# A change to a kernel

A Trainium2 kernel in Tile for eight cores. Each change is traced through the code before it is run; then its result is given, and at the end why.

## The reference

~~~python
import math
import jax, jax.numpy as jnp
from jax import lax
import numpy as np
D_MODEL = 1024
BATCH = 1
SEQ = 2048
DEPTH = 1
EXPAND = 2
D_INNER = EXPAND * D_MODEL
D_SB = D_INNER // 2
D_SSD = D_INNER - D_SB
SB_HEAD_DIM = 64
SB_HEADS = D_SB // SB_HEAD_DIM
SB_BLOCK = 128
SSD_HEAD_DIM = 64
SSD_HEADS = D_SSD // SSD_HEAD_DIM
SSD_GROUPS = 2
SSD_STATE = 128
SSD_CHUNK = 128
CONV_W = 4
CONV_DIM = D_SSD + 2 * SSD_GROUPS * SSD_STATE
D_IN_PROJ = 4 * D_SB + D_SSD + CONV_DIM + SSD_HEADS
EPS = 1e-6
kernel_name = "hymba_stickbreaking_ssd_layer"
def rmsnorm(x, w):
    xf = x.astype(jnp.float32)
    y = xf * lax.rsqrt(jnp.mean(xf * xf, axis=-1, keepdims=True) + EPS)
    return (y * w.astype(jnp.float32)).astype(x.dtype)
def causal_depthwise_conv(u, w, b):
    l = u.shape[1]
    up = jnp.pad(u, ((0, 0), (CONV_W - 1, 0), (0, 0)))
    out = b
    for i in range(CONV_W):
        out = out + up[:, i:i + l] * w[i]
    return out
def stick_breaking_attention(q, k, v):
    b, l, h, d = q.shape
    nb = l // SB_BLOCK
    scale = 1.0 / math.sqrt(d)
    qb = q.astype(jnp.float32).reshape(b, nb, SB_BLOCK, h, d).transpose(1, 0, 2, 3, 4)
    kf = k.astype(jnp.float32)
    vf = v.astype(jnp.float32)
    key_pos = jnp.arange(l)
    def block(args):
        qi, i = args
        z = jnp.einsum('bqhd,bkhd->bhqk', qi, kf) * scale
        q_pos = i * SB_BLOCK + jnp.arange(SB_BLOCK)
        mask = key_pos[None, :] < q_pos[:, None]
        log_keep = jnp.where(mask, jax.nn.log_sigmoid(-z), 0.0)
        rest = lax.cumsum(log_keep, axis=3, reverse=True) - log_keep
        w = jnp.where(mask, jnp.exp(jax.nn.log_sigmoid(z) + rest), 0.0)
        return jnp.einsum('bhqk,bkhd->bqhd', w, vf)
    o = lax.map(block, (qb, jnp.arange(nb)))
    return o.transpose(1, 0, 2, 3, 4).reshape(b, l, h, d)
def ssd_chunked(xh, dt, a, Bm, Cm):
    b, l, h, p = xh.shape
    g, n = Bm.shape[2], Bm.shape[3]
    hpg = h // g
    c = l // SSD_CHUNK
    Q = SSD_CHUNK
    x = (xh.astype(jnp.float32) * dt[..., None]).reshape(b, c, Q, g, hpg, p)
    dA = (dt * a).reshape(b, c, Q, g, hpg).transpose(0, 1, 3, 4, 2)
    Bc = Bm.astype(jnp.float32).reshape(b, c, Q, g, n)
    Cc = Cm.astype(jnp.float32).reshape(b, c, Q, g, n)
    a_cs = jnp.cumsum(dA, axis=-1)
    seg = a_cs[..., :, None] - a_cs[..., None, :]
    tri = jnp.tril(jnp.ones((Q, Q), dtype=bool))
    Lmat = jnp.exp(jnp.where(tri, seg, -jnp.inf))
    cb = jnp.einsum('bctgn,bcsgn->bcgts', Cc, Bc)
    wts = cb[:, :, :, None] * Lmat
    y_diag = jnp.einsum('bcgkts,bcsgkp->bctgkp', wts, x)
    decay_to_end = jnp.exp(a_cs[..., -1:] - a_cs)
    states = jnp.einsum('bcsgn,bcgks,bcsgkp->bcgkpn', Bc, decay_to_end, x)
    chunk_decay = jnp.exp(a_cs[..., -1])
    def step(carry, inp):
        st, dec = inp
        return carry * dec[..., None, None] + st, carry
    init = jnp.zeros((b, g, hpg, p, n), jnp.float32)
    _, states_in = lax.scan(step, init, (jnp.moveaxis(states, 1, 0), jnp.moveaxis(chunk_decay, 1, 0)))
    states_in = jnp.moveaxis(states_in, 0, 1)
    y_off = jnp.einsum('bctgn,bcgkpn,bcgkt->bctgkp', Cc, states_in, jnp.exp(a_cs))
    return (y_diag + y_off).reshape(b, l, h, p)
def hybrid_layer(x, norm_w, w_in, q_norm_w, k_norm_w, conv_w, conv_b, dt_bias,
                 A_log, D_skip, sb_norm_w, ssd_norm_w, w_out):
    b, l, _ = x.shape
    hn = rmsnorm(x, norm_w)
    proj = hn @ w_in
    i1 = D_SB; i2 = 2 * D_SB; i3 = 3 * D_SB; i4 = 4 * D_SB
    i5 = i4 + D_SSD; i6 = i5 + CONV_DIM
    q, k, v, z_sb, z_ssd, xBC, dt_raw = jnp.split(proj, [i1, i2, i3, i4, i5, i6], axis=-1)
    q = rmsnorm(q.reshape(b, l, SB_HEADS, SB_HEAD_DIM), q_norm_w)
    k = rmsnorm(k.reshape(b, l, SB_HEADS, SB_HEAD_DIM), k_norm_w)
    v = v.reshape(b, l, SB_HEADS, SB_HEAD_DIM)
    o_sb = stick_breaking_attention(q, k, v).reshape(b, l, D_SB).astype(x.dtype)
    y_sb = rmsnorm(o_sb * jax.nn.silu(z_sb), sb_norm_w)
    xBC = jax.nn.silu(causal_depthwise_conv(xBC, conv_w, conv_b))
    xs, Bm, Cm = jnp.split(xBC, [D_SSD, D_SSD + SSD_GROUPS * SSD_STATE], axis=-1)
    xs = xs.reshape(b, l, SSD_HEADS, SSD_HEAD_DIM)
    dt = jax.nn.softplus(dt_raw.astype(jnp.float32) + dt_bias.astype(jnp.float32))
    a = -jnp.exp(A_log.astype(jnp.float32))
    y = ssd_chunked(xs, dt, a,
                    Bm.reshape(b, l, SSD_GROUPS, SSD_STATE),
                    Cm.reshape(b, l, SSD_GROUPS, SSD_STATE))
    y = y + D_skip.astype(jnp.float32)[:, None] * xs.astype(jnp.float32)
    y = y.reshape(b, l, D_SSD).astype(x.dtype)
    y_ssd = rmsnorm(y * jax.nn.silu(z_ssd), ssd_norm_w)
    mixed = jnp.concatenate([y_sb, y_ssd], axis=-1)
    return x + mixed @ w_out
def setup_float32(seed: int = 0) -> dict:
    key = jax.random.key(0)
    ks = jax.random.split(key, 14)
    f32 = jnp.float32
    x = jax.random.normal(ks[0], (BATCH, SEQ, D_MODEL), f32)
    norm_w = 1.0 + 0.02 * jax.random.normal(ks[1], (DEPTH, D_MODEL), f32)
    w_in = jax.random.normal(ks[2], (DEPTH, D_MODEL, D_IN_PROJ), f32) * D_MODEL ** -0.5
    q_norm_w = 1.0 + 0.02 * jax.random.normal(ks[3], (DEPTH, SB_HEAD_DIM), f32)
    k_norm_w = 1.0 + 0.02 * jax.random.normal(ks[4], (DEPTH, SB_HEAD_DIM), f32)
    conv_w = jax.random.normal(ks[5], (DEPTH, CONV_W, CONV_DIM), f32) * CONV_W ** -0.5
    conv_b = 0.01 * jax.random.normal(ks[6], (DEPTH, CONV_DIM), f32)
    u = jax.random.uniform(ks[7], (DEPTH, SSD_HEADS), f32)
    dt0 = jnp.exp(u * (math.log(0.1) - math.log(0.001)) + math.log(0.001))
    dt_bias = dt0 + jnp.log(-jnp.expm1(-dt0))
    A_log = jnp.log(jax.random.uniform(ks[8], (DEPTH, SSD_HEADS), f32, minval=1.0, maxval=16.0))
    D_skip = 1.0 + 0.02 * jax.random.normal(ks[9], (DEPTH, SSD_HEADS), f32)
    sb_norm_w = 1.0 + 0.02 * jax.random.normal(ks[10], (DEPTH, D_SB), f32)
    ssd_norm_w = 1.0 + 0.02 * jax.random.normal(ks[11], (DEPTH, D_SSD), f32)
    w_out = jax.random.normal(ks[12], (DEPTH, D_INNER, D_MODEL), f32) * D_INNER ** -0.5
    return {"x": x, "norm_w": norm_w, "w_in": w_in, "q_norm_w": q_norm_w,
            "k_norm_w": k_norm_w, "conv_w": conv_w, "conv_b": conv_b,
            "dt_bias": dt_bias, "A_log": A_log, "D_skip": D_skip,
            "sb_norm_w": sb_norm_w, "ssd_norm_w": ssd_norm_w, "w_out": w_out}
def reference_float32(x, norm_w, w_in, q_norm_w, k_norm_w, conv_w, conv_b, dt_bias,
              A_log, D_skip, sb_norm_w, ssd_norm_w, w_out):
    for layer in range(DEPTH):
        x = hybrid_layer(x, norm_w[layer], w_in[layer], q_norm_w[layer], k_norm_w[layer],
                         conv_w[layer], conv_b[layer], dt_bias[layer], A_log[layer],
                         D_skip[layer], sb_norm_w[layer], ssd_norm_w[layer], w_out[layer])
    return x
_drawn_inputs = setup_float32
def setup_float32(seed=0):
    import zlib
    import numpy as np
    out = dict(_drawn_inputs(seed))
    spreads = {}
    factors = {'q_norm_w': 8.0,
     'k_norm_w': 8.0,
     'conv_b': 7.279,
     'D_skip': 7.032,
     'sb_norm_w': 5.843,
     'ssd_norm_w': 5.686}
    for name, (base, spread) in spreads.items():
        noise = np.random.default_rng([zlib.crc32(name.encode()), seed]).standard_normal(out[name].shape)
        drawn = base * np.exp(spread * noise) if base else spread * noise
        out[name] = __import__('jax').numpy.asarray(drawn.astype(out[name].dtype))
    for name, factor in factors.items():
        out[name] = (out[name] * factor).astype(out[name].dtype)
    return out
def setup_inputs():
    return {k: jnp.asarray(v).astype(jnp.bfloat16) for k, v in setup_float32(0).items()}
def reference(**inputs):
    out = reference_float32(**{k: v.astype(jnp.float32) for k, v in inputs.items()})
    return jax.tree.map(lambda v: v.astype(jnp.bfloat16), out)
~~~

## The kernel

This version passes the check below. Parts that the changes do not touch are left out, as marked.

~~~python
from concourse import bass, mybir
F32 = mybir.dt.float32
BF = mybir.dt.bfloat16
AF = mybir.ActivationFunctionType
ALU = mybir.AluOpType
AX = mybir.AxisListType
EPS = 1e-6
NEG = -29952.0
def input_shard_spec():
    return {}
def hi16(ap):
    names = " ".join("abcd"[i] for i in range(len(ap.shape) - 2))
    v = ap.bitcast(BF)
    return v.rearrange(f"p {names} (f two) -> p {names} f two", two=2)[..., 1]
def kernel(tc, ins, outs):
    nc = tc.nc
    x, w_in, w_out, out = ins["x"], ins["w_in"], ins["w_out"], outs[0]
    PS = bass.MemoryType.PSUM
    groups = [list(range(8))]
    pid = nc.sync.partition_id()
    pid_act = nc.scalar.partition_id()
    from contextlib import ExitStack
    es = ExitStack()
    with es, nc.allow_non_contiguous_dma(reason="small parameter loads"):
        cst = es.enter_context(tc.tile_pool(name="cst", bufs=1))
        per = es.enter_context(tc.tile_pool(name="per", bufs=1))
        ps = es.enter_context(tc.tile_pool(name="ps", bufs=1, space=PS))
        spp = es.enter_context(tc.tile_pool(name="spp", bufs=1))
        lat = spp
        def k2(name, shape, dt=F32):
            return spp.tile(shape, dt, name=name, tag="k2", bufs=7)
        def mmt(name, dt=F32, tag="mm", bufs=2):
            return ps.tile([128, 512 if dt == F32 else 1024], dt, name=name, tag=tag, bufs=bufs)
        st = per.tile([128, 2, 2, 1024], BF, name="st", tag="st", bufs=1)
        xo = st[:, 0]
        nc.sync.dma_start(out=xo[:, 0, :], in_=x[0, bass.ds(pid * 128, 128), :])
        nc.scalar.dma_start(out=xo[:, 1, :], in_=x[0, bass.ds(pid_act * 128 + 1024, 128), :])
        ident = cst.tile([128, 128], BF, name="ident")
        nc.gpsimd.memset(ident[:], 0.0)
        nc.gpsimd.affine_select(out=ident[:], in_=ident[:], compare_op=ALU.not_equal, fill=1.0, base=0, pattern=[[-1, 128]], channel_multiplier=1)
        mhalf = cst.tile([128, 8], F32, name="mhalf")
        nc.vector.memset(mhalf[:], -0.5)
        nw = cst.tile([128, 8], BF, name="nw")
# ... lines 44 to 51 stand in the diff
        for s in range(3):
            wload(W1[:, :, s * 128:(s + 1) * 128], pid * 128 + s * 1024)
# ... lines 54 to 60 stand in the diff
            nc.gpsimd.tensor_tensor(out=dst, in0=dst, in1=mhalf[:, 0:n], op=ALU.pow)
        def late_loads(behind):
            ld = []
            for h in range(2):
                ld.append(nc.sync.dma_start(out=qkw[h * 64:h * 64 + 64, 0:1], in_=ins["q_norm_w"][0, :].rearrange("(p o) -> p o", o=1)))
                ld.append(nc.sync.dma_start(out=qkw[h * 64:h * 64 + 64, 1:2], in_=ins["k_norm_w"][0, :].rearrange("(p o) -> p o", o=1)))
# ... lines 67 to 77 stand in the diff
            ld.append(nc.sync.dma_start(out=onw[:, 8:16], in_=ins["ssd_norm_w"][0, :].rearrange("(k p) -> p k", p=128)))
            for i in ld:
                tc.add_manual_dep(i.ins, behind.ins.name, mybir.DependencyInfo(mybir.DependencyClass.Sync, mybir.DependencyReason.DATA), reason="behind the all-gather")
        hT = [per.tile([128, 8, 8, 128], BF, name=f"hT{p}", tag="big", bufs=2) for p in range(2)]
        hown = [st[:, 1, p, :].rearrange("p (k t) -> p k t", k=8) for p in range(2)]
        for p in range(2):
            ssx = cst.tile([128, 1], F32, name=f"ssx{p}")
            hn = k2("hn", [128, 1024], BF)
            nc.scalar.activation(hn[:], xo[:, p, :], AF.Square, accum_out=ssx[:])
            rx = cst.tile([128, 1], F32, name=f"rx{p}")
            rsq(rx[:], ssx[:], 1.0 / 1024, 1)
            nc.vector.tensor_scalar(out=hn[:], in0=xo[:, p, :], scalar1=rx[:], scalar2=None, op0=ALU.mult)
            tpp = mmt("tpx", BF)
            for k in range(8):
                nc.tensor.transpose(tpp[:, k * 128:(k + 1) * 128], hn[:, k * 128:(k + 1) * 128], ident[:])
            hw = nc.vector.tensor_tensor(out=hown[p], in0=tpp[:].rearrange("p (k t) -> p k t", k=8),
                                         in1=nw[:].unsqueeze(2).to_broadcast([128, 8, 128]), op=ALU.mult)
            with tc.collective(replica_groups=groups, shared_outs=[hT[p][:]], sems=1) as cc:
                (rs,) = cc.sems
                inc = cc.remote_dma_broadcast_einops(hT[p][:].rearrange("p r k t -> p r (k t)"), st[:, 1, p, :], remote_sem=rs, repeat="R p f -> S p R f")
                cc.wait_inc(rs, inc, acquire=[hT[p][:]])
        def h_tile(T, k):
            return hT[T // 8][:, T % 8, k, :]
        late_loads(hw)
        ones = cst.tile([128, 128], BF, name="ones")
        nc.vector.memset(ones[:], 1.0)
        nones = cst.tile([128, 128], BF, name="nones")
        nc.vector.memset(nones[:], -1.0)
        ntri = cst.tile([128, 128], BF, name="ntri")
        nc.gpsimd.affine_select(out=ntri[:], in_=nones[:], compare_op=ALU.is_gt, fill=0.0, base=0, pattern=[[-1, 128]], channel_multiplier=1)
        zero = cst.tile([128, 128], BF, name="zero")
        nc.vector.memset(zero[:], 0.0)
        sbmask = cst.tile([128, 128], BF, name="sbmask")
        nc.gpsimd.affine_select(out=sbmask[:], in_=zero[:], compare_op=ALU.is_gt, fill=NEG, base=0, pattern=[[1, 128]], channel_multiplier=-1)
        sdmask = cst.tile([128, 128], BF, name="sdmask")
        nc.gpsimd.affine_select(out=sdmask[:], in_=zero[:], compare_op=ALU.is_ge, fill=NEG, base=0, pattern=[[1, 128]], channel_multiplier=-1)
        onesf = cst.tile([128, 128], F32, name="onesf")
        nc.vector.memset(onesf[:], 1.0)
        triuf = cst.tile([128, 128], F32, name="triuf")
        nc.gpsimd.affine_select(out=triuf[:], in_=onesf[:], compare_op=ALU.is_ge, fill=0.0, base=0, pattern=[[1, 128]], channel_multiplier=-1)
        triu = cst.tile([128, 128], BF, name="triu")
        nc.vector.tensor_copy(triu[:], triuf[:])
        qz = [per.tile([128, 2048], BF, name=f"qz{h}") for h in range(2)]
        for h in range(2):
            nc.vector.memset(qz[h][64 - 64 * h:128 - 64 * h, :], 0.0)
        kT = per.tile([128, 2048], BF, name="kT")
        v = per.tile([128, 16, 128], BF, name="v")
        dtr = per.tile([128, 16, 2], F32, name="dtr")
        wqk = cst.tile([128, 1], F32, name="wqk")
        nc.vector.tensor_scalar(out=wqk[:], in0=qkw[:, 0:1], scalar1=qkw[:, 1:2], scalar2=0.125, op0=ALU.mult, op1=ALU.mult)
        def proj_qkv(T):
            acc = mmt("pqkv")
            for k in range(8):
                nc.tensor.matmul(acc[:, 0:386], lhsT=h_tile(T, k), rhs=W1[:, k, :], start=(k == 0), stop=(k == 7))
            rs_ = k2("raw", [128, 2, 4, 64])
            raw, sq = rs_[:, 0], rs_[:, 1]
            rf = raw.rearrange("p a b -> p (a b)")
            nc.scalar.copy(rf, acc[:, 0:256])
            nc.scalar.copy(v[:, T, :], acc[:, 256:384])
            nc.vector.tensor_tensor(out=dtr[:, T, :], in0=acc[:, 384:386], in1=hp[:, 0, :], op=ALU.add)
            nc.scalar.activation(sq.rearrange("p a b -> p (a b)"), rf, AF.Square)
            ss = cst.tile([128, 4], F32, name="ssq", tag="ssq", bufs=4)
            nc.vector.tensor_reduce(ss[:], sq, axis=AX.X, op=ALU.add)
            rq = cst.tile([128, 4], F32, name="rq", tag="rq", bufs=4)
            rsq(rq[:], ss[:], 1.0 / 64, 4)
            qn = spp.tile([128, 4, 64], BF, name="qn", tag="qn", bufs=4)
            nc.vector.tensor_tensor(out=qn[:], in0=raw, in1=rq[:].unsqueeze(2).to_broadcast([128, 4, 64]), op=ALU.mult)
            return qn
        def turn_qk(T, qn):
            tq = mmt("tq", BF, tag="tp", bufs=1)
            qf = qn[:].rearrange("p a b -> p (a b)")
            nc.tensor.transpose(tq[:, 0:128], qf[:, 0:128], ident[:])
            nc.tensor.transpose(tq[:, 128:256], qf[:, 128:256], ident[:])
            sl = slice(T * 128, T * 128 + 128)
            for h in range(2):
                hs = slice(64 * h, 64 * h + 64)
# ... lines 154 to 183 stand in the diff
            for k in range(8):
                nc.tensor.matmul(acc[:, 0:256], lhsT=h_tile(T, k), rhs=W2[:, k, :], start=(k == 0), stop=(k == 7))
            nc.vector.tensor_copy(zh[:, T, :], acc[:, 0:256])
        Et = {}
        def alloc_e(Q):
            if Q == 3:
                e3 = per.tile([128, 6, 2048], BF, name="e3", tag="e3", bufs=1)
            for J in range(Q + 1):
                for h in range(2):
                    if J == Q:
                        Et[Q, J, h] = per.tile([128, 1280], BF, name=f"E{Q}{J}{h}", tag="Ed", bufs=4)[:]
                    elif Q == 3:
                        Et[Q, J, h] = e3[:, 2 * J + h, :]
                    else:
                        Et[Q, J, h] = per.tile([128, 2048], BF, name=f"E{Q}{J}{h}", tag="Eo", bufs=4)[:]
        DOFF = [0, 512, 896, 1152]
        def evw(Q, J, h, b):
            if J == Q:
                return Et[Q, J, h][:, DOFF[b]:DOFF[b] + 512 - 128 * b], 128 * b
            return Et[Q, J, h][:, 512 * b:512 * b + 512], 0
        G = {}
        Yd = {}
        class Step:
            def __init__(self, u, Q, j1, h):
                self.u, self.Q, self.j1, self.h = u, Q, j1, h
                self.diag = j1 >= 4 * Q
                self.offs = [max(0, 128 * (j - 4 * Q)) for j in (j1, j1 - 1)]
            def first(self):
                S = spp.tile([128, 1024], F32, name="S", tag="S", bufs=4)
                self.z, self.S = [], []
                at = 0
                Q, h = self.Q, self.h
                for a in range(2):
                    j, off = self.j1 - a, self.offs[a]
                    n = 512 - off
                    z = mmt("z", tag=f"z{self.u % 2}", bufs=2)
                    nc.tensor.matmul(z[:, 0:n], lhsT=kT[:, j * 128:(j + 1) * 128], rhs=qz[h][:, Q * 512 + off:Q * 512 + 512], start=True, stop=True)
                    if self.diag:
                        nc.tensor.matmul(z[:, 0:128], lhsT=ident[:], rhs=sbmask[:], start=False, stop=True, skip_group_check=True)
                    nc.scalar.activation(S[:, at:at + n], z[:, 0:n], AF.Softplus)
                    self.z.append(z)
                    self.S.append(S[:, at:at + n])
                    at += n
                self.out = None
                self.Y = [None, self.S[0]]
                if self.diag:
                    last = self.j1 % 4 == 1
                    if last:
                        self.Y[0] = Yd[Q, h]
                        self.Y[1] = self.grow(Yd[Q, h], self.S[0])
                    if not last or Q > 0:
                        self.out = Yd[Q, h] = self.grow(self.Y[1], self.S[1])
                elif self.j1 > 1:
                    Y = k2("Y", [128, 512])
                    nc.gpsimd.tensor_tensor(out=Y[:], in0=self.S[0], in1=self.S[1], op=ALU.add)
                    self.out = Y[:]
            def grow(self, Y, S):
                n = S.shape[1]
                Y2 = k2("Y", [128, 512])
                nc.gpsimd.tensor_copy(Y2[:, 0:128], S[:, 0:128])
                nc.gpsimd.tensor_tensor(out=Y2[:, 128:n], in0=Y, in1=S[:, 128:n], op=ALU.add)
                return Y2[:, 0:n]
            def second(self):
                for a in range(2):
                    z, S, Y = self.z[a], self.S[a], self.Y[a]
                    n = S.shape[1]
                    nc.tensor.matmul(z[:, 0:n], lhsT=ntri[:], rhs=hi16(S), start=False, stop=True, skip_group_check=True)
# ... lines 251 to 253 left out
                    nc.vector.tensor_tensor(out=evw(self.Q, j // 4, self.h, j % 4)[0], in0=z[:, 0:n], in1=S, op=ALU.subtract)
        def carry(Q, J, Ys):
# ... lines 256 to 259 left out
            if J == 2 * Q:
                G[Q] = cst.tile([128, 6, 8], F32, name=f"R{Q}")
                nc.vector.tensor_copy(G[Q][:, J - 1, :], cs[:, 0:8])
            else:
                nc.vector.tensor_tensor(out=G[Q][:, J - 1, :], in0=cs[:, 0:8], in1=G[Q][:, J, :], op=ALU.add)
        def gates(Q):
            z4 = zh[:, 4 * Q:4 * Q + 4, :]
            nc.scalar.activation(z4, z4, AF.Silu)
        def silu_xbc(i, hf):
            xb = xbc[i][:, 1024 * hf:1024 * hf + 1024]
            nc.scalar.activation(xb, xb, AF.Silu)
        grecv = [[lat.tile([128, 8, 2, 64], BF, name=f"gr{i}{p}") for p in range(2)] for i in range(2)]
        def exchange(i, Q, gsend):
            dst = grecv[i][Q // 2][:, :, Q % 2, :]
            with tc.collective(replica_groups=groups, shared_outs=[dst], sems=1) as cc:
                (rs,) = cc.sems
                inc = cc.remote_dma_broadcast_einops(dst, gsend[:], remote_sem=rs, rearrange="R p S f -> S p R f")
                cc.wait_inc(rs, inc, acquire=[dst])
        def send4(i, g, Q):
            tp = mmt("tg", BF, tag="tp", bufs=1)
            for a in range(4):
                nc.tensor.transpose(tp[:, a * 128:(a + 1) * 128], g[:, a, :], ident[:])
            gsend = lat.tile([128, 8, 64], BF, name="gs", tag="gs", bufs=2)
            nc.vector.tensor_copy(gsend[:].rearrange("p a b -> p (a b)"), tp[:, 0:512])
            exchange(i, Q, gsend)
        oacc, Gq = {}, {}
        def exp_g(Q):
            if Q > 0:
                Gq[Q] = cst.tile([128, 6, 2, 4], F32, name=f"G{Q}")
                nc.scalar.activation(Gq[Q][:, 0:2 * Q].rearrange("p a b c -> p (a b c)"), G[Q][:, 0:2 * Q, :].rearrange("p a b -> p (a b)"), AF.Exp, scale=-1.0)
        def exp_e(Q, J, h):
            E = Et[Q, J, h]
            nc.scalar.activation(E, E, AF.Exp)
        def pv(Q, J, half):
            o = mmt("o")
            ov = o[:].rearrange("p (i h d) -> p i h d", i=4, h=2)
            for i in range(4):
                for h in range(2):
                    bs = [b for b in half if J < Q or b <= i]
                    for n, b in enumerate(bs):
                        e, off = evw(Q, J, h, b)
                        nc.tensor.matmul(ov[:, i, h, :], lhsT=e[:, i * 128 - off:i * 128 - off + 128], rhs=v[:, 4 * J + b, 64 * h:64 * h + 64],
                                         start=(n == 0), stop=(n == len(bs) - 1))
            if J == Q:
                oacc[Q] = lat.tile([128, 4, 2, 64], F32, name="oacc", tag="oacc", bufs=2)
                nc.vector.tensor_copy(oacc[Q][:], ov)
            else:
                acc = oacc[Q]
                tmp = k2("otmp", [128, 4, 2, 64])
                gb = Gq[Q][:, 2 * J + half[0] // 2, :, :].rearrange("p h i -> p i h").unsqueeze(3).to_broadcast([128, 4, 2, 64])
                nc.vector.tensor_tensor(out=tmp[:], in0=ov, in1=gb, op=ALU.mult)
                nc.gpsimd.tensor_tensor(out=acc[:], in0=acc[:], in1=tmp[:], op=ALU.add)
        def pv_list(Q):
            r = [(0.9, lambda: pv(Q, Q, (0, 1, 2, 3)))]
            for J in range(Q - 1, -1, -1):
                for half in ((2, 3), (0, 1)):
                    r.append((0.6, lambda J=J, half=half: pv(Q, J, half)))
            return r
        def attn_end(Q):
            g = lat.tile([128, 4, 128], BF, name="gsb", tag="gb", bufs=1)
            nc.vector.tensor_tensor(out=g[:], in0=oacc[Q][:].rearrange("p i h d -> p i (h d)"), in1=zh[:, 4 * Q:4 * Q + 4, 0:128], op=ALU.mult)
            return lambda: send4(0, g, Q)
        dts = per.tile([128, 32], F32, name="dts")
        ab = cst.tile([128, 2], F32, name="ab")
# ... lines 324 to 331 left out
        diagD = cst.tile([128, 128], BF, name="diagD")
        state = lat.tile([128, 128], F32, name="state")
        fl = lambda t: t[:].rearrange("p a b -> p (a b)")
        nab = cst.tile([128, 2], F32, name="nab")
        def ssd_da():
            nc.vector.tensor_tensor(out=dA[:], in0=dtb, in1=nab[:].unsqueeze(1).to_broadcast([128, 16, 2]), op=ALU.mult)
            nc.vector.tensor_copy(dAh[:], fl(dA))
            nc.vector.tensor_tensor(out=dAl[:], in0=fl(dA), in1=dAh[:], op=ALU.subtract)
        def ssd_setup():
# ... lines 341 to 350 left out
            for h in range(2):
                hsl = slice(64 * h, 64 * h + 64)
                nc.vector.tensor_scalar(out=diagD[:, hsl], in0=ident[:, hsl], scalar1=hp[:, 2, h:h + 1], scalar2=None, op0=ALU.mult)
            nc.vector.memset(state[:], 0.0)
        Lt, wts, xds = {}, {}, {}
        La = [per.tile([128, 4, 2, 2, 128], BF, name=f"L{i}", tag=f"W{1 + 2 * i}", bufs=1) for i in range(0)]
        def ssd_seg(p2):
            c2 = 2 * p2
            if p2 % 4 == 0:
                La.append(per.tile([128, 4, 2, 2, 128], BF, name=f"L{p2 // 4}", tag=("W1", "L1")[p2 // 4], bufs=1))
            ar = mmt("ar")
            for a in range(4):
# ... lines 363 to 366 left out
                nc.tensor.matmul(sl, lhsT=ident[:], rhs=sdmask[:], start=False, stop=True)
# ... lines 368 to 373 left out
        def ssd_a(p2):
            cb = mmt("cb")
            for a in range(2):
                cs = slice((2 * p2 + a) * 128, (2 * p2 + a) * 128 + 128)
                nc.tensor.matmul(cb[:, a * 128:a * 128 + 128], lhsT=xbc[1][:, cs], rhs=xbc[2][:, cs], start=True, stop=True)
# ... lines 379 to 394 left out
            nc.gpsimd.tensor_tensor(out=xde[:], in0=xdt[:], in1=de2, op=ALU.mult)
            wts[p2] = wt, xdt, bt, xde
        gss = {}
        stbs = {}
        def ssd_s(p2):
# ... lines 400 to 404 left out
            for a in range(2):
# ... lines 406 to 409 left out
                if c < 15:
                    for h in range(2):
                        hsl = slice(64 * h, 64 * h + 64)
                        nc.vector.scalar_tensor_tensor(out=state[:, hsl], in0=state[:, hsl], scalar=dec[:, c, h:h + 1], in1=st[:, a * 128 + 64 * h:a * 128 + 64 * h + 64], op0=ALU.mult, op1=ALU.add)
        def ssd_b(p2):
# ... lines 415 to 417 left out
            for a in range(2):
                c = 2 * p2 + a
                cs = slice(c * 128, c * 128 + 128)
                y = yd[:, a * 128:a * 128 + 128]
                nc.tensor.matmul(y, lhsT=xbc[0][:, cs], rhs=diagD[:], start=True, stop=True)
                for h in range(2):
                    nc.tensor.matmul(y[:, 64 * h:64 * h + 64], lhsT=wt[:, a, h, :], rhs=xdt[:, 2 * a + h, :], start=False, stop=True, skip_group_check=True)
                nc.tensor.matmul(yo[:, a * 128:a * 128 + 128], lhsT=xbc[2][:, cs], rhs=stbs[c][:], start=True, stop=True)
# ... lines 426 to 428 left out
            nc.vector.tensor_tensor(out=y1[:], in0=yo.rearrange("p (a d) -> p a d", d=64), in1=ea[:, c2:c2 + 2, :].rearrange("p a b -> p (a b)").unsqueeze(2).to_broadcast([128, 4, 64]), op=ALU.mult)
            nc.vector.tensor_tensor(out=y1f, in0=yd, in1=y1f, op=ALU.add)
            Q, half = divmod(p2, 2)
            if half == 0:
                gss[Q] = lat.tile([128, 4, 128], BF, name="gssd", tag="g", bufs=2)
            g = gss[Q][:, 2 * half:2 * half + 2, :]
            nc.gpsimd.tensor_tensor(out=g, in0=y1f.rearrange("p (a b) -> p a b", a=2), in1=zh[:, c2:c2 + 2, 128:256], op=ALU.mult)
        wo = [None, None]
        onwf = cst.tile([128, 16], F32, name="onwf")
        nc.vector.tensor_copy(onwf[:], onw[:])
        xrs = [None]
        def load_wo():
            xr = per.tile([128, 2, 1024], BF, name="xr", tag="W2", bufs=1)
            xrs[0] = xr
            for Q in range(4):
                nc.sync.dma_start(out=xr[64 * (Q % 2):64 * (Q % 2) + 64, Q // 2, :], in_=x[0, bass.ds(pid * 64 + Q * 512, 64), :])
            for i in range(2):
                wo[i] = per.tile([128, 8, 1024], BF, name=f"wo{i}", tag="big", bufs=2)
            for m in (*range(8, 16), *range(8)):
                w = wo[m // 8][:, m % 8, :]
                nc.sync.dma_start(out=w, in_=w_out[0, m * 128:(m + 1) * 128, :])
        def scale_wo(m):
            w = wo[m // 8][:, m % 8, :]
            if m % 3 == 0:
                nc.scalar.activation(w, w, AF.Copy, scale=onwf[:, m:m + 1])
            elif m % 3 == 1:
                nc.gpsimd.tensor_scalar(out=w, in0=w, scalar1=onwf[:, m:m + 1], scalar2=None, op0=ALU.mult)
            else:
                nc.vector.tensor_scalar(out=w, in0=w, scalar1=onwf[:, m:m + 1], scalar2=None, op0=ALU.mult)
        def rnorm(i, p):
            sq = k2("sqg", [128, 8, 2, 64], BF)
            nc.vector.tensor_tensor(out=sq[:], in0=grecv[i][p][:], in1=grecv[i][p][:], op=ALU.mult)
# ... lines 461 to 463 left out
            ss = cst.tile([128, 1], F32, name=f"ss{i}{p}")
            nc.vector.tensor_copy(ss[:], sp[:, 0:1])
            r = cst.tile([128, 1], F32, name=f"r{i}{p}")
            rsq(r[:], ss[:], 1.0 / 1024, 1)
            return r
        def rnorm_q(Q):
            p, q = divmod(Q, 2)
            hs = slice(64 * q, 64 * q + 64)
            sq = k2("sqq", [128, 8, 64], BF)
            nc.vector.tensor_tensor(out=sq[:], in0=grecv[0][p][:, :, q, :], in1=grecv[0][p][:, :, q, :], op=ALU.mult)
# ... lines 474 to 476 left out
            r = cst.tile([128, 1], F32, name=f"rq{Q}")
            nc.vector.tensor_copy(r[hs, :], sp[hs, 0:1])
            nc.gpsimd.tensor_scalar(out=r[hs, :], in0=r[hs, :], scalar1=1.0 / 1024, scalar2=EPS, op0=ALU.mult, op1=ALU.add)
            nc.gpsimd.tensor_tensor(out=r[hs, :], in0=r[hs, :], in1=mhalf[hs, 0:1], op=ALU.pow)
            return r
        def share(ob, Q0, nq, ns):
            q0 = Q0 % 2
            ofull = per.tile([128, 8, 1024], BF, name="ofull", tag="e3", bufs=1) if Q0 not in shared else shared[Q0]
            shared[Q0] = ofull
            P = slice(64 * q0, 64 * q0 + 64 * nq)
            dst = ofull[P, :, ns]
            with tc.collective(replica_groups=groups, shared_outs=[dst], sems=1) as cc:
                (rs,) = cc.sems
                inc = cc.remote_dma_broadcast_einops(dst, ob[P, ns], remote_sem=rs, repeat="R p f -> S p R f")
                cc.wait_inc(rs, inc, acquire=[dst])
            for q in range(nq):
                Q = Q0 + q
                hs = slice(64 * (q0 + q), 64 * (q0 + q) + 64)
                nc.sync.dma_start(out=out[0, Q * 512:Q * 512 + 512, ns].rearrange("(s t) d -> t s d", t=64), in_=ofull[hs, :, ns])
        shared = {}
        NS = [slice(0, 512), slice(512, 1024)]
        def half_ssd(p):
            r = rnorm(1, p)
            t = per.tile([128, 1024], F32, name=f"ot{p}", tag=("W3", "L1")[p], bufs=1)
            for ns in NS:
# ... lines 502 to 504 left out
                nc.vector.scalar_tensor_tensor(out=t[:, ns], in0=op[:], scalar=r[:], in1=xrs[0][:, p, ns], op0=ALU.mult, op1=ALU.add)
            return t
        def half_sb(p, t):
            r = rnorm(0, p)
            ob = ob_[0][:, p, :]
            for ns in NS:
# ... lines 511 to 513 left out
                nc.vector.scalar_tensor_tensor(out=ob[:, ns], in0=op[:], scalar=r[:], in1=t[:, ns], op0=ALU.mult, op1=ALU.add)
            share(ob, 2 * p, 2, slice(0, 1024))
        def half_sb_q(Q, t, ob):
            p, q = divmod(Q, 2)
            hs = slice(64 * q, 64 * q + 64)
            r = rnorm_q(Q)
            for ns in NS:
                op = mmt("op", tag="mm", bufs=2)
                for s in range(8):
                    nc.tensor.matmul(op[hs, :], lhsT=grecv[0][p][:, s, q, :], rhs=wo[0][:, s, ns], start=(s == 0), stop=(s == 7))
                nc.vector.scalar_tensor_tensor(out=ob[hs, ns], in0=op[hs, :], scalar=r[hs, :], in1=t[hs, ns], op0=ALU.mult, op1=ALU.add)
                share(ob, Q, 1, ns)
        fill = []
        credit = [0.0]
        tq_wait, cv_wait = [], []
        def pull(budget):
            credit[0] += budget
            while fill and credit[0] > 0:
                c, f = fill.pop(0)
                f()
                credit[0] -= c
            credit[0] = min(credit[0], 0.0)
        def drain():
            while fill:
                fill.pop(0)[1]()
            credit[0] = 0.0
        def qkv_piece(T):
            tq_wait.append((T, proj_qkv(T)))
            if len(tq_wait) > 3:
                turn_qk(*tq_wait.pop(0))
        def turn_next():
            if tq_wait:
                turn_qk(*tq_wait.pop(0))
        def xbc_piece(i, q4):
            proj_xbc(i, q4)
            if cv_wait:
                fill.insert(0, (1.05, lambda c=cv_wait.pop(0): conv(*c)))
            cv_wait.append((i, q4))
        u0 = [0]
        STEP = 1.9
        def attend(Q):
            alloc_e(Q)
            steps = []
            for j1 in range(4 * Q + 3, 0, -2):
                for h in range(2):
                    steps.append(Step(u0[0], Q, j1, h))
                    u0[0] += 1
            steps[0].first()
            pend = None
            for u, sp in enumerate(steps):
                pull(STEP)
                if u + 1 < len(steps):
                    steps[u + 1].first()
                sp.second()
                if pend:
                    carry(*pend)
                    pend = None
                J = sp.j1 // 2
                if sp.h == 1 and 0 < J <= 2 * Q:
                    pend = (Q, J, [steps[u - 1].out, sp.out])
            if pend:
                carry(*pend)
        def exps(Q, J):
            for h in range(2):
                exp_e(Q, J, h)
                pull(1.15 if J == Q else 1.8)
        with tc.manual_schedule(engines={mybir.EngineType.PE, mybir.EngineType.Activation}):
            def turns(T1):
                while tq_wait and tq_wait[0][0] <= T1:
                    turn_next()
            def do(c, f):
                fill.append((c, f))
            nc.scalar.activation(ab[:], hp[:, 1, :], AF.Exp)
            nc.vector.tensor_scalar(out=nab[:], in0=ab[:], scalar1=-1.0, scalar2=None, op0=ALU.mult)
            for T in range(7):
                qkv_piece(T)
            for T in range(7, 11):
# ... lines 591 to 623 stand in the diff
                exps(2, J)
                for p2 in range(4 - 2 * J, 6 - 2 * J):
                    ssd_seg(p2)
# ... lines 627 to 656 stand in the diff
                    order.append((0.55, lambda p2=p2: ssd_a(p2)))
                if p2 > 0:
# ... lines 659 to 670 stand in the diff
                for h in range(2):
                    fill += order[:2]
# ... lines 673 to 700 stand in the diff
            exps(1, 1)
            fill.insert(0, pvs.pop(0))
            exps(1, 0)
            fill[0:0] = pvs
            while len(fill) > 1:
                fill.pop(0)[1]()
            attn_end(1)()
            drain()
            half_sb_q(1, ts[0], ob_[0][:, 0, :])
~~~

## The check

Each version is built for the chip and then run in the instruction-level simulator with its race detector on. The run must end, and the outputs must be finite and agree with the reference within bounds. A version can fail by a data race, a semaphore race, a deadlock, NaN or inf, wrong values, a read of memory that it has not written, or a refusal by the build. The simulator fills memory that was never written with NaN and refuses most reads of bytes that still belong to an earlier tile. Tile gives a tile its slot at its first write; tiles of one tag take their slots in the order in which the code first writes them, while other ready work may be reordered; a deadlock over slots is found when the kernel is built.

## Change 1, to the kernel above

~~~diff
--- before.py
+++ after.py
@@ -44,8 +44,8 @@
         nc.sync.dma_start(out=nw[:], in_=ins["norm_w"][0, :].rearrange("(k p) -> p k", p=128))
         W1 = per.tile([128, 8, 386], BF, name="W1", tag="W1", bufs=1)
         W2 = per.tile([128, 8, 256], BF, name="W2", tag="W2", bufs=1)
-        W3 = per.tile([128, 8, 384], BF, name="W3", tag="W3", bufs=1)
-        grp = pid // 4
+        W3 = per.tile([128, 8, 192], BF, name="W3", tag="W3", bufs=1)
+        grp4 = pid // 4 * 4
         def wload(dst, off):
             n = dst.shape[2]
             return nc.sync.dma_start(out=dst, in_=w_in[0, :, bass.ds(off, n)].rearrange("(k p) c -> p k c", p=128))
@@ -54,7 +54,7 @@
         wload(W1[:, :, 384:386], pid * 2 + 6656)
         qkw = cst.tile([128, 2], BF, name="qkw")
         hp = cst.tile([128, 3, 2], BF, name="hp")
-        cw = cst.tile([128, 3, 5], BF, name="cw")
+        cw = cst.tile([128, 2, 5], BF, name="cw")
         onw = cst.tile([128, 16], BF, name="onw")
         def rsq(dst, src, scale, n):
             nc.gpsimd.tensor_scalar(out=dst, in0=src, scalar1=scale, scalar2=EPS, op0=ALU.mult, op1=ALU.add)
@@ -67,11 +67,12 @@
             for i, nm in enumerate(("dt_bias", "A_log", "D_skip")):
                 ld.append(nc.sync.dma_start(out=hp[:, i, :], in_=ins[nm][0:1, bass.ds(pid * 2, 2)].to_broadcast([128, 2])))
             ld.append(wload(W3[:, :, 0:128], pid * 128 + 5120))
-            ld.append(wload(W3[:, :, 128:256], grp * 128 + 6144))
-            ld.append(wload(W3[:, :, 256:384], grp * 128 + 6400))
-            for i, off in enumerate((pid * 128, grp * 128 + 1024, grp * 128 + 1280)):
-                ld.append(nc.sync.dma_start(out=cw[:, i, 0:4], in_=ins["conv_w"][0, :, bass.ds(off, 128)].rearrange("w p -> p w")))
-                ld.append(nc.sync.dma_start(out=cw[:, i, 4:5], in_=ins["conv_b"][0, bass.ds(off, 128)].rearrange("(p o) -> p o", o=1)))
+            ld.append(wload(W3[:, :, 128:160], pid * 32 + 6144))
+            ld.append(wload(W3[:, :, 160:192], pid * 32 + 6400))
+            for i, rows, off in ((0, slice(0, 128), pid * 128), (1, slice(0, 32), pid * 32 + 1024), (1, slice(32, 64), pid * 32 + 1280)):
+                n = rows.stop - rows.start
+                ld.append(nc.sync.dma_start(out=cw[rows, i, 0:4], in_=ins["conv_w"][0, :, bass.ds(off, n)].rearrange("w p -> p w")))
+                ld.append(nc.sync.dma_start(out=cw[rows, i, 4:5], in_=ins["conv_b"][0, bass.ds(off, n)].rearrange("(p o) -> p o", o=1)))
             for s in range(2):
                 ld.append(wload(W2[:, :, s * 128:(s + 1) * 128], pid * 128 + (3 + s) * 1024))
             ld.append(nc.sync.dma_start(out=onw[:, 0:8], in_=ins["sb_norm_w"][0, :].rearrange("(k p) -> p k", p=128)))
@@ -154,30 +155,50 @@
                 nc.vector.tensor_scalar(out=qz[h][hs, sl], in0=tq[hs, 0:128], scalar1=wqk[hs, :], scalar2=None, op0=ALU.mult)
             nc.scalar.copy(kT[:, sl], tq[:, 128:256])
         xbc = [per.tile([128, 2048], BF, name=f"xbc{i}") for i in range(3)]
-        cwf = cst.tile([128, 3, 5], F32, name="cwf")
-        nc.vector.tensor_copy(cwf[:], cw[:])
+        cwf = cst.tile([128, 2, 5], F32, name="cwf")
+        nc.vector.tensor_copy(cwf[:, 0, :], cw[:, 0, :])
+        nc.vector.tensor_copy(cwf[0:64, 1, :], cw[0:64, 1, :])
         dgs = {}
         U = {}
+        NCH = (128, 64)
+        conv_out = [xbc[0][:], None]
         def proj_xbc(i, q4):
+            n = NCH[i]
             if q4 == 0:
                 dgs[i] = spp.tile([128, 4, 128], BF, name="dg", tag="dg", bufs=2)
                 for t in range(4):
-                    nc.vector.tensor_scalar(out=dgs[i][:, t, :], in0=ident[:], scalar1=cwf[:, i, t:t + 1], scalar2=None, op0=ALU.mult)
+                    nc.vector.tensor_scalar(out=dgs[i][0:n, t, 0:n], in0=ident[0:n, 0:n], scalar1=cwf[0:n, i, t:t + 1], scalar2=None, op0=ALU.mult)
+                if i == 1:
+                    bc = per.tile([128, 2048], BF, name="bc", tag="e3", bufs=1)
+                    conv_out[1] = bc[0:64, :]
             acc = mmt("pc")
             for k in range(8):
-                nc.tensor.matmul(acc[:], lhsT=W3[:, k, i * 128:(i + 1) * 128], rhs=hT[q4 // 2][:, 4 * (q4 % 2):4 * (q4 % 2) + 4, k, :], start=(k == 0), stop=(k == 7))
+                nc.tensor.matmul(acc[0:n, :], lhsT=W3[:, k, i * 128:i * 128 + n], rhs=hT[q4 // 2][:, 4 * (q4 % 2):4 * (q4 % 2) + 4, k, :], start=(k == 0), stop=(k == 7))
             u = spp.tile([128, 516], BF, name="U", tag="U", bufs=3)
             if q4 == 0:
-                nc.vector.memset(u[:, 0:3], 0.0)
+                nc.vector.memset(u[0:n, 0:3], 0.0)
             else:
-                nc.vector.tensor_copy(u[:, 0:3], U[i, q4 - 1][:, 512:515])
-            nc.scalar.copy(u[:, 3:515], acc[:])
+                nc.vector.tensor_copy(u[0:n, 0:3], U[i, q4 - 1][0:n, 512:515])
+            nc.scalar.copy(u[0:n, 3:515], acc[0:n, :])
             U[i, q4] = u
         def conv(i, q4):
+            n = NCH[i]
             cv = mmt("cv")
             for t in range(4):
-                nc.tensor.matmul(cv[:], lhsT=dgs[i][:, t, :], rhs=U[i, q4][:, t:t + 512], start=(t == 0), stop=(t == 3))
-            nc.scalar.activation(xbc[i][:, 512 * q4:512 * q4 + 512], cv[:], AF.Identity, bias=cwf[:, i, 4:5])
+                nc.tensor.matmul(cv[0:n, :], lhsT=dgs[i][0:n, t, 0:n], rhs=U[i, q4][0:n, t:t + 512], start=(t == 0), stop=(t == 3))
+            nc.scalar.activation(conv_out[i][:, 512 * q4:512 * q4 + 512], cv[0:n, :], AF.Identity, bias=cwf[0:n, i, 4:5])
+            if (i, q4) == (1, 3):
+                share_bc()
+        bcd = nc.dram_tensor("bc_all", [512, 2048], BF)
+        def share_bc():
+            with tc.collective(replica_groups=groups, shared_outs=[bcd[:, :]], sems=1) as cc:
+                (rs,) = cc.sems
+                inc = cc.remote_dma_broadcast_einops(bcd[:, :], conv_out[1], remote_sem=rs, repeat="R p f -> S (R p) f")
+                cc.wait_inc(rs, inc, acquire=[bcd[:, :]])
+            bv = bcd[:, :].rearrange("(r k p) f -> r k p f", k=2, p=32)
+            for k in range(2):
+                for r in range(4):
+                    nc.sync.dma_start(out=xbc[1 + k][32 * r:32 * r + 32, :], in_=bv[bass.ds(grp4 + r, 1), k, :, :].rearrange("o p f -> (o p) f"))
         zh = per.tile([128, 16, 256], BF, name="zh", tag="st", bufs=1)
         def proj_z(T):
             acc = mmt("pz")
@@ -591,33 +612,31 @@
                 do(1.7, lambda T=T: qkv_piece(T))
             attend(0)
             drain()
-            xb = [(2.1, lambda c=(i, q4): xbc_piece(*c)) for i in range(3) for q4 in range(4)]
+            xb = [(2.1, lambda c=(i, q4): xbc_piece(*c)) for i in (1, 0) for q4 in range(4)]
             for T in range(11, 15):
                 qkv_piece(T)
-            for T in range(3):
-                proj_z(T)
+            fill += xb[0:2]
+            drain()
             turns(11)
             do(1.7, lambda: qkv_piece(15))
-            for T in range(3, 8):
+            fill += xb[2:5]
+            for T in range(8):
                 do(1.06, lambda T=T: proj_z(T))
-                do(0.15, turn_next)
-            fill += xb[:5]
+                if T < 4:
+                    do(0.15, turn_next)
             attend(2)
             while tq_wait:
                 fill.pop(0)[1]()
             nc.scalar.activation(dts[:], dtr[:].rearrange("p a b -> p (a b)"), AF.Softplus)
             ssd_da()
-            for Q in range(2):
-                gates(Q)
-                pull(1.5)
             fill += xb[5:]
+            do(1.05, lambda: conv(*cv_wait.pop(0)))
             exps(0, 0)
             ssd_setup()
             exps(2, 2)
             exp_g(2)
             ends = {}
             pvs = [(0.9, lambda: pv(0, 0, (0, 1, 2, 3)))] + pv_list(2)
-            fill[0:0] = [pvs.pop(0), pvs.pop(0)]
             for p2 in range(2):
                 ssd_seg(p2)
             for J in (1, 0):
@@ -627,30 +646,19 @@
                 for p2 in range(2 - 2 * J, 4 - 2 * J):
                     ssd_exp(p2)
                     pull(0.5)
-                fill[0:0] = [pvs.pop(0), pvs.pop(0)]
             for p2 in range(6, 8):
                 ssd_seg(p2)
             for p2 in range(4, 8):
                 ssd_exp(p2)
                 pull(0.5)
-            fill.append((0.0, lambda: ends.update({0: attn_end(0)})))
-            fill.append((1.05, lambda: conv(*cv_wait.pop(0))))
-            fill.append((0.3, lambda: ends[0]()))
-            attend(3)
             drain()
-            pvs = pv_list(3)
-            for T in range(8, 16):
-                do(1.06, lambda T=T: proj_z(T))
+            fill += pvs
+            for Q in range(2):
+                gates(Q)
             for i in (1, 2, 0):
-                silu_xbc(i, 0)
-                pull(0.9)
-            drain()
-            load_wo()
-            for i in (1, 2, 0):
-                silu_xbc(i, 1)
-            gates(2)
-            gates(3)
-            exp_g(3)
+                for hf in range(2):
+                    silu_xbc(i, hf)
+                    pull(0.9)
             order = []
             for p2 in range(9):
                 if p2 < 8:
@@ -659,12 +667,30 @@
                     order.append((0.15, lambda p2=p2: ssd_s(p2 - 1)))
                 if p2 > 1:
                     order.append((0.6, lambda p2=p2: ssd_b(p2 - 2)))
-                if p2 > 2 and p2 % 2 == 1:
-                    order.append((0.3, lambda p2=p2: send4(1, gss[p2 // 2 - 1], p2 // 2 - 1)))
             order.append((0.6, lambda: ssd_b(7)))
-            last_send = (0.3, lambda: send4(1, gss[3], 3))
+            sends = [(0.3, lambda Q=Q: send4(1, gss[Q], Q)) for Q in range(4)]
+            zs = [(1.06, lambda T=T: proj_z(T)) for T in range(8, 16)]
+            do(0.0, lambda: ends.update({0: attn_end(0)}))
+            for a in range(11):
+                fill.append(order.pop(0))
+                if zs and a % 2 == 0:
+                    fill.append(zs.pop(0))
+                if a == 4:
+                    do(0.3, lambda: ends[0]())
+            fill += [order.pop(0), zs.pop(0), order.pop(0), sends.pop(0)]
+            fill += zs
+            do(0.0, load_wo)
+            fill.append(sends.pop(0))
+            attend(3)
+            drain()
+            pvs = pv_list(3)
+            gates(2)
+            gates(3)
+            do(0.0, lambda: ends.update({2: attn_end(2)}))
+            exp_g(3)
             fill += order[:3]
             order = order[3:]
+            do(0.3, lambda: ends[2]())
             exps(3, 3)
             do(*pvs.pop(0))
             for J in (2, 1, 0):
@@ -673,28 +699,23 @@
                     order = order[2:]
                     exp_e(3, J, h)
                     pull(1.8)
-                fill += [pvs.pop(0), order.pop(0), pvs.pop(0), order.pop(0)]
-            do(0.0, lambda: ends.update({2: attn_end(2)}))
-            fill += order[:2]
-            do(0.3, lambda: ends[2]())
+                for m in range(8 + 5 * (2 - J), min(16, 13 + 5 * (2 - J))):
+                    scale_wo(m)
+                fill += [pvs.pop(0), pvs.pop(0)]
+            fill += order
             do(0.0, lambda: ends.update({3: attn_end(3)}))
-            fill += order[2:4]
-            do(0.3, lambda: ends[3]())
-            fill += order[4:]
-            for m in range(8, 16):
-                do(0.0, lambda m=m: scale_wo(m))
-            do(0.3, lambda: 0)
-            fill.append(last_send)
-            for m in range(8):
-                do(0.0, lambda m=m: scale_wo(m))
             ts, ob_ = {}, {}
             def alloc_ob():
                 ob_[0] = per.tile([128, 2, 1024], BF, name="obs", tag="W1", bufs=1)
+            for m in range(8):
+                do(0.0, lambda m=m: scale_wo(m))
             do(4.5, lambda: ts.update({0: half_ssd(0)}))
+            do(0.3, lambda: ends[3]())
+            fill += sends
+            do(4.5, lambda: half_sb_q(0, ts[0], ob_[0][:, 0, :]))
+            fill.insert(-1, (0.0, alloc_ob))
             do(4.5, lambda: ts.update({1: half_ssd(1)}))
-            do(0.0, alloc_ob)
             do(4.5, lambda: half_sb(1, ts[1]))
-            do(4.5, lambda: half_sb_q(0, ts[0], ob_[0][:, 0, :]))
             attend(1)
             exp_g(1)
             pvs = pv_list(1)
~~~

### Trace

1. Hunks in order.
 - Loads: `W3` shrinks to [128, 8, 192]; `grp` becomes `grp4 = pid // 4 * 4`; `cw` becomes [128, 2, 5].
 - `late_loads`: B and C weights load as 32 columns per core each; `cw` slot 1 is filled on rows 0:32 and 32:64.
 - `proj_xbc` and `conv`: `NCH = (128, 64)`, a new tile `bc` (tag `e3`), a DRAM tensor `bcd`, and the collective `share_bc` with eight DMAs into `xbc[1]` and `xbc[2]`.
 - Schedule, first part: xBC pieces run i=1 then i=0; `proj_z` 0..7, `gates(0)`, `gates(1)` and the silu calls move; SSD pieces and `proj_z` 8..15 become fill for `attend(3)`, followed by `load_wo`.
 - Schedule, second part: the SSD `send4` calls leave the `order` loop for a list `sends`; the tail is reordered.

2. Weight columns. The projection has xs at 5120..6143, B at 6144..6399 and C at 6400..6655. Core 5 loads B columns 160..191 and C columns 160..191. Group 1 owns 128..255, so `grp4 = 4` and ranks 4..7 supply 128..159 up to 224..255. Core 0 is the first trip and core 7 the last (224..255). The convolution offsets 1024 and 1280 plus `pid*32` match. This closes.

3. Is any of `cw` read unwritten? `cwf[0:64, 1, :]` is copied from `cw[0:64, 1, :]`, filled by rows 0:32 and 32:64, columns 0:4 and 4:5. Later reads use `cwf[0:n, i, ...]` with n=64 for i=1. `dgs[1][0:64, t, 0:64]` is fully written before its matmul, and `u[0:64, 0:515]` covers reads up to `t + 512 = 515`. No unwritten byte is met.

4. The DRAM layout. Each core sends 64 rows with `"R p f -> S (R p) f"`, and 8*64 = 512 is the height of `bcd`. The view `(r k p)` with k=2, p=32 puts B of rank r at k=0 and C at k=1. `xbc[1 + k][32 * r:32 * r + 32, :]` receives rank `grp4 + r`. All four r and both k cover 128 partitions of both tiles. The read comes after `cc.wait_inc(rs, inc, acquire=[bcd[:, :]])`. `bcd` has one writer per row block and no earlier use, so no remote write can overrun a reader.

5. Is `share_bc` reached before the silu calls? `xb[0:2]` are (1,0) and (1,1); `xb[2:5]` are (1,2), (1,3) and (0,0). The piece (0,0) inserts `conv(1, 3)`, whose last line calls `share_bc()`. The `attend(2)` fill costs about 1.7 + 6.3 + 3.15 + 8.48 + 0.6 = 20.2, against 12 * 1.9 = 22.8. The later `conv(*cv_wait.pop(0))` finishes (0,3), and `drain()` precedes the silu calls. This closes.

6. Slots of tag `e3`: `bc` is first written in `conv(1, 0)`, `e3` in `attend(3)`, `ofull` in `share`. The last reader of `bc` is the collective, traced before `attend(3)`, so the chain has no cycle. `big` and `W2` are retaken by `load_wo`, which follows every `proj_z` in `fill`; the xBC pieces were drained earlier. `W3` shrinks, while its later user `ot0` needs 4096 bytes.

7. Now the SSD fill, written out. The loop gives `order` as: 0 a0; 1 a1; 2 s0; 3 a2; 4 s1; 5 b0; 6 a3; 7 s2; 8 b1; 9 a4; 10 s3; 11 b2; 12 a5; 13 s4; 14 b3; 15 a6; 16 s5; 17 b4; 18 a7; 19 s6; 20 b5; 21 s7; 22 b6; 23 b7. Here a, s and b stand for `ssd_a`, `ssd_s` and `ssd_b`.

8. `for a in range(11)` moves indices 0..10. `zs` gives one piece at a = 0, 2, 4, 6, 8, 10, six in all. Next comes `fill += [order.pop(0), zs.pop(0), order.pop(0), sends.pop(0)]`: b2, `proj_z(14)`, a5, send 0. The remaining `proj_z(15)` and `load_wo` follow, then `fill.append(sends.pop(0))`, which is send 1.

9. Does send 0 have its data? `ssd_b` fills `gss[Q][:, 2 * half:2 * half + 2, :]` with `Q, half = divmod(p2, 2)`. Send 0 needs b0 and b1, at indices 5 and 8. Both are before it.

10. Does send 1 have its data? It is `send4(1, gss[1], 1)` and needs b2 (half 0) and b3 (half 1). b2 is index 11 and is in `fill`. b3 is index 14, still in `order` when send 1 is appended. `attend(3)` and `drain()` then run every entry of `fill`, including send 1. Only afterwards does `fill += order[:3]` add s4, b3 and a6. So b3 is issued after send 1.

11. Can anything put b3's write ahead of that read? `pull` and `drain` both take `fill.pop(0)`, and the only insertions at the front come from `xbc_piece`, long finished. Dependencies follow the traced order, so b3's write becomes a later access to be held behind the read. The `gss` entry exists, since b2 created it, so Python raises no missing key.

12. What does send 1 read? `for a in range(4)` runs `nc.tensor.transpose(tp[:, a * 128:(a + 1) * 128], g[:, a, :], ident[:])`. For a = 0 and 1 the source was written by b2. For a = 2 and 3 it is `gss[1][:, 2:4, :]`, without a writer. Tag `g` has two buffers. b2 first writes `gss[1]` before send 0 reads `gss[0]`, so `gss[1]` takes the second, fresh slot. Those 2*128 bf16 elements per partition were never written and hold the simulator's NaN fill.

13. If the run went on past the read, `gsend` would carry NaN to `grecv[1][0][:, :, 1, :]`, and `rnorm(1, 0)` with `half_ssd(0)` would put it into output rows of quarter 1.

14. Remaining places. Sends 2 and 3 follow `fill += order` and have b4..b7. `fill.insert(-1, (0.0, alloc_ob))` lands before `half_sb_q(0, ...)`. `half_ssd(1)` follows all sends, and `half_sb(1, ...)` follows the attention sends of 2 and 3. `oacc`'s two buffers suffice, because `attn_end(0)` and `attn_end(2)` both precede the fill of `pv(3, 3, ...)`. `gb`, with one buffer, is sent before each reuse. `scale_wo` covers 8..12, then 13..15, then none (`range(18, 16)`), then 0..7, all before `half_ssd(0)`.

15. Forecast. The fault in steps 10 to 12 is certain on every schedule: the second SSD send transposes half a tile whose writer is issued later. It comes before any output is produced. The nature of the fault is a read of never-written memory; the NaN fill makes a NaN report the nearest alternative. No earlier failure was found in the new B/C exchange.

Verdict before the run: it reads memory that it has not written, or goes out of bounds (chance of passing: 4 in 100).

### Result

The version produced NaN or inf.

~~~text
concourse.bass_interp.WorkerFailure: Worker process crashed during simulation: 1 (exit code 1), 2 (exit code 1), 4 (exit code 1), 5 (exit code 1), 7 (exit code 1), 8 (exit code 1)
Worker 1 raised bass_rust.NonfiniteError: tg_2002 has 32768 nan elements, 50%
(The other workers' errors are in this exception's `raised`, and on stderr.)
~~~

## Trying a fix

Steps 10 to 12 found it. `tg_2002` is the PSUM tile `tg` of send 1: its 32768 NaN elements are 128 partitions times the 256 columns of a = 2 and 3, half of the 512 transposed. Send 1 must follow b3; b6 needs its `g` slot.

~~~diff
--- before.py
+++ after.py
@@ -681,5 +681,4 @@
             fill += zs
             do(0.0, load_wo)
-            fill.append(sends.pop(0))
             attend(3)
             drain()
@@ -691,4 +690,5 @@
             fill += order[:3]
             order = order[3:]
+            fill.append(sends.pop(0))
             do(0.3, lambda: ends[2]())
             exps(3, 3)
~~~

`order[:3]` is s4, b3, a6, so both halves of `gss[1]` are written before send 1. b4 reuses the slot of send 0; b6, at index 22, comes after send 1, so two `g` buffers still suffice. `half_ssd(0)` still follows sends 0 and 1. The transpose waits for b3 only. The remaining risk is a later fault that the NaN hid, in the reordered tail or the exchange. Chance of passing: 85 in 100.

The patched version passed the check.

The pass confirms that send 1 needed `ssd_b(3)` queued first. The patch cures the fault; the version was not run on a chip. It gives up send 1's place in the fill of `attend(3)`; moving `ssd_s(4)` and `ssd_b(3)` ahead of it would keep that place. In the forecast, "The transpose waits for b3 only" is false: two transposes read what b2 wrote, and `tp` has one buffer.

## Why change 1 failed

The deciding rule is the code's traced order: a read depends only on writes traced before it, and the check states the NaN fill. In the earlier kernel the test `p2 > 2 and p2 % 2 == 1` appended each of the first three sends after its second `ssd_b`, and `last_send` was queued after the rest of `order`.

On a chip the fault does harm, not run: stale bytes for chunks 6 and 7 would be broadcast, and the printed code sends quarter 1 only once.

The trace in hindsight. Steps 8, 10 and 12 reached the real cause. Step 15 named the fault rightly but ranked its report wrongly: it made NaN only "the nearest alternative", and the run reported NaN. Step 11 is false in "the only insertions at the front come from `xbc_piece`": `fill.insert(0, pvs.pop(0))` and `fill[0:0] = pvs` also insert there, though only after `attend(1)`, so its conclusion stands. Step 13's path into the output rests partly on the left-out matmul lines of `rnorm` and `half_ssd`. The pass of the patched version supports the closures on the B/C exchange and the slots; no second fault showed.

To carry over. When work is moved between deferred lists by counted pops, write the list out by index and check that every producer of a tile's parts is queued before its consumer, above all where a drain separates the remainder.
